# Transformer layer with attention, gated recurrence and 32 top-four routed experts

A Trainium2 kernel in Tile, and a series of changes to it. Each change is traced through the code, then its result is given.

The kernel takes 256 tokens in two 128-row tiles through a layer norm, split-precision input projections, attention and a gated recurrence, an output projection with residual, a second norm with a router, 32 experts and a final norm. PE and SP run in program order under `tc.manual_schedule(engines={ENG.PE, ENG.SP})`, and the vector and scalar engines do so inside two blocks; Tile schedules the rest and makes all semaphores. In the expert loop SP streams weight chunks into rotating slots, PE gathers up to `CAP` tokens with one-hot matrices and multiplies them through the gate-up and down weights, and `combine` adds gated results into `acc`. At the end the four PSUM tiles `fps` collect `acc`, the rest of the held expert pair, the conditional `extra` blocks for overflowing experts and the last pair, and the final norm reads them.

## The inputs

The reference program's inputs, by name, type and shape:

~~~text
x: float32 [1, 256, 1024]
ln0_g: float32 [1024]
ln0_b: float32 [1024]
w_in: float32 [1, 1024, 2560]
conv_w: float32 [1, 4, 512]
conv_b: float32 [1, 512]
w_rg_a: float32 [1, 8, 64, 64]
b_rg_a: float32 [1, 8, 64]
w_rg_x: float32 [1, 8, 64, 64]
b_rg_x: float32 [1, 8, 64]
lru_lambda: float32 [1, 512]
lam_q1: float32 [1, 64]
lam_k1: float32 [1, 64]
lam_q2: float32 [1, 64]
lam_k2: float32 [1, 64]
subln_g: float32 [1, 128]
w_out: float32 [1, 1024, 1024]
ln1_g: float32 [1, 1024]
ln1_b: float32 [1, 1024]
w_router: float32 [1, 1024, 32]
b_router: float32 [1, 32]
w_gu: float32 [1, 32, 1024, 2048]
b_gu: float32 [1, 32, 2048]
w_down: float32 [1, 32, 1024, 1024]
b_down: float32 [1, 32, 1024]
ln2_g: float32 [1, 1024]
ln2_b: float32 [1, 1024]
~~~

## The kernel

This version passes the check below. Parts that the changes do not touch are left out, as marked.

~~~python
import math
from contextlib import ExitStack
import concourse.bass as bass
import concourse.tile as tile
from concourse import mybir
from concourse._compat import with_exitstack
from concourse.masks import make_identity
F32 = mybir.dt.float32
F32R = mybir.dt.float32r
I32 = mybir.dt.int32
AF = mybir.ActivationFunctionType
OP = mybir.AluOpType
AX = mybir.AxisListType
ENG = mybir.EngineType
P = 128
D = 1024
T = 256
NT = T // P
KT = D // P
H = 4
NE = 32
CAP = 64
OCAP = 32
NX = 15
FIXED = 4
WIDE = 12
ALPHA = 2.0 ** 0.25
EPS = 1e-5
LAM_INIT = 0.8 - 0.6 * math.exp(-0.0)
BIG = 1e30
BIGGEST = 3.4028234663852886e38
NW1 = 6
LATE = 21
NPRE = 4
SLOTS = (0, 0, 0, 0, 2, 1, 0, 4, 0, 5)
NH = 6
NU = 4
FIN = (10, 12)
WARM = 9
SB = 4
LOP = ((0, 2, 3), (1, 3), (1, 3), (0, 1, 3), (0, 1, 2, 3), (0, 2), (1,))
RING = 1024
TKW = dict(schedule_with_timeline_sim=True)
GROUPS = [[e, e + 1] for e in range(0, NE, 2)]
@with_exitstack
def trunk(ctx, tc, x, ln0_g, ln0_b, w_in, conv_w, conv_b, w_rg_a, b_rg_a, w_rg_x, b_rg_x,
          lru_lambda, lam_q1, lam_k1, lam_q2, lam_k2, subln_g, w_out, ln1_g, ln1_b,
          w_router, b_router, w_gu, b_gu, w_down, b_down, ln2_g, ln2_b, out):
    nc = tc.nc
    ctx.enter_context(tc.manual_schedule(engines={ENG.PE, ENG.SP}))
    V, A, PE, G, SP = nc.vector, nc.scalar, nc.tensor, nc.gpsimd, nc.sync
    PSUM = bass.MemoryType.PSUM
    keep = ctx.enter_context(tc.tile_pool(name="keep", bufs=1))
    wpool = ctx.enter_context(tc.tile_pool(name="wpool", bufs=NW1, reuse_waits="tile"))
    sb, sa, sr = ExitStack(), ExitStack(), ExitStack()
    pb = sb.enter_context(tc.tile_pool(name="pb", bufs=1, side="right"))
    pr = sr.enter_context(tc.tile_pool(name="pr", bufs=1, side="right"))
    pa = sa.enter_context(tc.tile_pool(name="pa", bufs=1))
    s1p, s2p = ExitStack(), ExitStack()
    psp = s1p.enter_context(tc.tile_pool(name="psp", bufs=4, space=PSUM, side="right"))
    pss = s2p.enter_context(tc.tile_pool(name="pss", bufs=2, space=PSUM))
    wpool2 = []
    def f32(ap):
        return ap.bitcast(F32)
    def ps1(name):
        return psp.tile([P, 512], F32, tag="ps", name=name)
    def ps2(name):
        return pss.tile([P, 2, 512], F32, tag="sc", name=name)
    acc = [keep.tile([P, D], F32, name=f"acc{t}") for t in range(NT)]
    def kunit(t, name, shape=(P, D)):
        return keep.tile(list(shape), F32, tag=f"K{t}", name=name)
    def unit(tag, name, shape=(P, 4, T), dtype=F32):
        return pa.tile(list(shape), dtype, tag=tag, name=name)
    def wtile(name, pool=0):
        return (wpool, *wpool2)[pool].tile([P, 4096], F32, tag=f"w{pool}", name=name)
    def load_in(c, parts=1, between=()):
        src = w_in[0][:, c * 512:(c + 1) * 512].rearrange("(j p) n -> p j n", p=P)
        ws = []
        ww = wtile(f"win{c}").rearrange("p (h j n) -> p h j n", h=2, j=4)
        for h in range(2):
            w = ww[:, h]
            n = 4 // parts
            for i in range(0, 4, n):
                SP.dma_start(w[:, i:i + n], src[:, 4 * h + i:4 * h + i + n])
            ws.append(w)
            for dst, src_s in between if h == 0 else ():
                SP.dma_start(dst, src_s)
        return ws
    def load_out(c):
        ws = []
        ww = wtile(f"wout{c}").rearrange("p (h j n) -> p h j n", h=2, j=2)
        for h in range(2):
            w = ww[:, h]
            o = c * 512 + h * 256
            SP.dma_start(w, w_out[0][o:o + 256, :].rearrange("(j p) n -> p j n", p=P))
            ws.append(w)
        return ws
    def in_pair(c, jp):
        return win[c][jp // 2][:, 2 * (jp % 2):2 * (jp % 2) + 2]
    tmps = [pa.tile([P, 2, T], F32, tag="s", bufs=SB, name=f"xn{k2}") for k2 in range(SB)]
# ... lines 101 to 107 left out
    distm = pa.tile([P, 384], F32, name="distm")
    lamt = pa.tile([1, 6, 64], F32, tag="s", bufs=SB, name="lamt")
    lamr, lam2 = lamt[:, 0:4], lamt[:, 4:6]
    rows_d = pa.tile([16, P], F32, tag="rows", name="rows_d")
    rows_c = pa.tile([32, P], F32, tag="rows", name="rows_c")
    rows_1 = keep.tile([16, P], F32, name="rows_1")
    row_s = pa.tile([1, P], F32, name="row_s")
# ... lines 115 to 125 left out
    for dst, src in ((rows_c[0:16, :], conv_w[0].rearrange("w (b c) -> (w b) c", c=P)),
# ... lines 127 to 129 left out
                     (rows_c[28:32, :], lru_lambda.rearrange("o (b c) -> (o b) c", c=P))):
        SP.dma_start(dst, src)
    G.memset(wg, 0.0)
    wgs = [(wg[g * 64:(g + 1) * 64, i, :, g * 64:(g + 1) * 64],
            w[0].rearrange("(b two) c d -> two c b d", two=2)[g])
           for i, w in enumerate((w_rg_a, w_rg_x)) for g in range(2)]
    win[3] = load_in(3, between=lams4 + wgs)
    for i, r in enumerate((ln1_g, ln1_b)):
        SP.dma_start(rows_1[8 * i:8 * i + 8, :], r[0].rearrange("(k c) -> k c", c=P))
    SP.dma_start(row_s, subln_g)
    win[2] = load_in(2)
    win[4] = load_in(4)
    wout[0] = load_out(0)
    wr = pb.tile([P, KT, NE], F32, name="wr")
    SP.dma_start(wr.rearrange("p (d j) e -> p d (j e)", j=2), w_router[0].rearrange("(d p j) e -> p d (j e)", p=P, j=2))
    br = pb.tile([1, NE], F32, name="br")
    SP.dma_start(br, b_router)
    bgu = pa.tile([P, 2, 512], F32, tag="atto", name="bgu")
    bgs = [keep.tile([P, 512], F32R, name=f"bgu{i}") for i in range(2)]
# ... lines 149 to 154 left out
    W = {}
# ... lines 156 to 158 left out
    def by_register(ex):
        return (w_gu[0][bass.ds(ex, 1)].rearrange("o (d p j) n -> p (o d) (j n)", p=P, j=2),
                w_down[0][bass.ds(ex, 1)].rearrange("o (g b p j) n -> p (o g) b (j n)", g=2, p=P, j=2))
    rows = {}
    def rows_of(e):
        if e not in rows:
            if e < FIXED:
                rows[e] = (w_gu[0, e].rearrange("(d p j) n -> p d (j n)", p=P, j=2),
                           w_down[0, e].rearrange("(g b p j) n -> p g b (j n)", g=2, p=P, j=2))
            else:
                rows[e] = by_register(nc.values_load(who[0][0:1, e:e + 1], engines=[ENG.SP], min_val=0, max_val=NE - 1))
        return rows[e]
# ... lines 171 to 188 left out
    def w_dn(e, m, j, c0, n):
        return W[e, KT + m % 2 * 2 + m // 2][:, j * D + c0:j * D + c0 + n]
    for _ in range(NPRE):
        load_chunk()
    ident = keep.tile([P, P], F32, name="ident")
    make_identity(nc, ident)
    warm = keep.tile([P, 1], F32, name="warm")
    eps_t = keep.tile([P, 1], F32, name="eps_t")
    V.memset(eps_t, EPS)
    zero_t = keep.tile([P, 1], F32, name="zero_t")
    V.memset(zero_t, 0.0)
    A.activation(warm, eps_t, AF.Sqrt)
    ones = keep.tile([P, P], F32, name="ones")
# ... lines 202 to 206 left out
    before = pb.tile([P, P], F32, name="before")
# ... lines 208 to 210 left out
    iota2 = keep.tile([P, 2, CAP], F32, name="iota2")
# ... lines 212 to 214 left out
    def ln_var(st, name, pool):
        mv = pool.tile([P, 2], F32, tag="mv", bufs=2, name=f"mv_{name}")
        V.bn_aggr(mv, st)
        rs = pool.tile([P, 1], F32, tag="rs", bufs=2, name=f"rs_{name}")
        sq[name] = A.activation(rs, mv[:, 1:2], AF.Sqrt, bias=eps_t, scale=1.0)
        return mv, rs
    def ln_finish(st, name, pool):
        mv, rs = ln_var(st, name, pool)
        V.reciprocal(rs, rs)
        return mv, rs
    def split(hi, src, lo, eng=None, act=True):
        if act:
            A.activation(hi, src, AF.Copy)
        else:
            V.tensor_copy(hi, src)
        return (eng or V).tensor_sub(lo, src, f32(hi))
    def bcast_row(ps, rows, j, start=True, stop=True):
        PE.matmul(ps, ident[:16, j:j + 1].to_broadcast([16, P]), rows, start=start, stop=stop, skip_group_check=True)
    def pairs(ap):
        return ap.rearrange("p (d q j) -> p d j q", q=P, j=2)
    def small_transpose(dst, src, ps, rows):
        PE.matmul(ps[:, :rows], src, ident[:rows, :rows], start=True, stop=True)
        V.tensor_copy(dst, ps[:, :rows])
    def pieces(name):
        return [pr.tile([P, 1024], F32R, tag=tag, bufs=n, name=f"{tag}{name}") for tag, n in (("hi", 4), ("lo", 3))]
    halves = {}
    def f32hi(c, jp):
        halves[c, jp] = [t.rearrange("p (j n) -> p j n", j=2) for t in pieces(f"{c}_{jp}")]
        return halves[c, jp][0]
    def split_lo(c, jp):
        hi, lo = halves[c, jp]
        (G if jp in LOP[c] else V).tensor_sub(lo, in_pair(c, jp), f32(hi))
    def split_in(c):
        last = None
        for jp in range(4):
            hi, lo = [t.rearrange("p (j n) -> p j n", j=2) for t in pieces(f"{c}_{jp}")]
            i = split(hi, in_pair(c, jp), lo, G if jp in LOP[c] else V)
            halves[c, jp] = hi, lo
            if jp not in LOP[c]:
                last = i
        return last
    def split_out(c):
        for j in range(4):
            if (c, j) == (1, 3):
                hi = pr.tile([P, 1024], F32R, tag="hi", bufs=4, name="hio1_3")
                lo = keep.tile([P, D], F32R, tag="K1", name="loo1_3")
            else:
                hi, lo = pieces(f"o{c}_{j}")
            split(hi, wout[c][j // 2][:, j % 2], lo, G if j in LOP[5 + c] else V)
            halves[5 + c, j] = hi, lo
    lps = [ps2(f"lnb{i}") for i in range(2)]
    wps = [lps[1][:, i] for i in range(2)]
    def busy(n, ps=None):
        for i in range(n):
            PE.matmul(wps[0][:, :P] if ps is None else ps, ident, ident, start=True, stop=True)
    busy(WARM)
    gb = pa.tile([P, 2, KT], F32, name="gb")
    hold = pr.tile([P, 1024], F32R, tag="hi", bufs=4, name="hold")
    V.memset(f32(hold[:, 0:1]), 0.0)
    xh = pr.tile([P, KT, T], F32R, tag="xh", name="xh")
    pst = [psp.tile([P, 2, T], F32, tag="ps", name=f"xT{k2}") for k2 in range(4)]
    st0 = [pa.tile([P, 2, 6], F32, tag="st", bufs=2, name=f"st0_{t}") for t in range(NT)]
    def stats(t, h):
        V.bn_stats(st0[t][:, h], xt[t][:, h * 512:(h + 1) * 512])
    def rows_n(t, mv, rs):
        V.tensor_scalar(xt[t], xt[t], mv[:, 0:1], rs, op0=OP.subtract, op1=OP.mult)
        for k in range(KT):
            PE.transpose(pst[k // 2][:, k % 2, t * P:(t + 1) * P], xt[t][:, k * P:(k + 1) * P], ident)
    def lnb_rows(i, ks):
        for k in ks:
            bcast_row(lps[i][:, k // 4, k % 4 * P:(k % 4 + 1) * P], rows_d, i * KT + k, k % 4 == 0)
    def scaled(k2):
        tmp = tmps[k2]
        for j in range(2):
            k = 2 * k2 + j
            if k2 % 2 == 0:
                A.activation(tmp[:, j], pst[k2][:, j], AF.Identity, bias=gb[:, 1, k:k + 1], scale=gb[:, 0, k:k + 1])
            else:
                V.tensor_scalar(tmp[:, j], pst[k2][:, j], gb[:, 0, k:k + 1], gb[:, 1, k:k + 1],
                                op0=OP.mult, op1=OP.add)
        if k2 % 2 == 0:
            A.activation(xh[:, 2 * k2:2 * k2 + 2], tmp, AF.Copy)
        else:
            V.tensor_copy(xh[:, 2 * k2:2 * k2 + 2], tmp)
    def rest(k2):
        sl = slice(2 * k2, 2 * k2 + 2)
        return V.tensor_sub(xo[:, sl], tmps[k2], f32(xh[:, sl]))
    with tc.manual_schedule(engines={ENG.DVE, ENG.Activation}):
# ... lines 303 to 308 left out
        stats(1, 1)
        mv1, rs1 = ln_var(st0[1], "ln0_1", pa)
        PE.matmul(wps[1][:, :16], rows_d, ident[:16, :16], start=True, stop=True)
        lnb_rows(0, range(4))
        A.activation(gb.rearrange("p r k -> p (r k)"), wps[1][:, :16], AF.Copy)
        A.activation(f32hi(0, 0), in_pair(0, 0), AF.Copy)
        V.reciprocal(rs1, rs1)
        rows_n(1, mv1, rs1)
        lnb_rows(0, range(4, 8))
        lnb_rows(1, range(8))
        split_lo(0, 0)
        A.activation(f32hi(0, 1), in_pair(0, 1), AF.Copy)
        scaled(1)
        scaled(0)
        rest(0)
        split_lo(0, 1)
        rest(1)
        A.activation(f32hi(0, 2), in_pair(0, 2), AF.Copy)
        split_lo(0, 2)
        scaled(3)
        scaled(2)
        rest(2)
        ln_xo = rest(3)
        ln_hi = A.activation(f32hi(0, 3), in_pair(0, 3), AF.Copy)
        split_lo(0, 3)
    def passes(c, jp, j, k, m):
        hi, lo = halves[c, jp]
        ms = slice(m * P, (m + 1) * P)
        return (hi[:, j, ms], xh[:, k]), (hi[:, j, ms], xo[:, k]), (lo[:, j, ms], xh[:, k])
    def proj(c, ps, ks, ms=(0, 1, 2, 3)):
        for k in ks:
            for m in ms:
                for i, (a, b) in enumerate(passes(c, k // 2, k % 2, k, m)):
                    PE.matmul(ps[m // 2][:, m % 2], a, b, start=k == 0 and m % 2 == 0 and i == 0,
                              stop=k == KT - 1 and i == 2, skip_group_check=True)
    def pj(c):
        return [psp.tile([P, 2, T], F32, tag="ps", name=f"pj{c}_{h}") for h in range(2)]
    with tc.issue_after(ln_hi.ins):
        for i in range(2):
            A.activation(lnb[i].rearrange("p (a b) -> p a b", a=2), lps[i], AF.Copy)
    ps = pj(0)
    proj(0, ps, range(KT))
    for h in range(2):
        A.activation(qT[:, 2 * h:2 * h + 2], ps[h], AF.Copy, scale=0.125)
    lo1 = split_in(1)
    ps = pj(1)
    proj(1, ps, range(KT))
    for h in range(2):
        A.activation(kT[:, 2 * h:2 * h + 2], ps[h], AF.Copy)
    with tc.issue_after(lo1.ins):
        for t in range(NT):
            for n in range(2):
# ... lines 361 to 363 left out
    lams = pa.tile([1, 2], F32, name="lams")
    lam1 = pa.tile([1, 1], F32, name="lam1")
    lam = pa.tile([P, 1], F32, name="lam")
# ... lines 367 to 380 left out
    def scores(h):
# ... lines 382 to 387 left out
        s = pa.tile([P, 2, 384], F32, tag="s", bufs=SB, name=f"s{h}")
# ... lines 389 to 391 left out
        mx = pa.tile([P, 2, 2], F32, tag="mx", bufs=2, name=f"mx{h}")
        zs = pa.tile([P, 2, 2], F32, tag="zs", bufs=2, name=f"zs{h}")
# ... lines 394 to 412 left out
    pc = pa.tile([P, 8, 4], F32, name="pc")
# ... lines 414 to 426 left out
    csp = pa.tile([P, 4], F32, name="csp")
    e1 = pa.tile([P, 4], F32, name="e1")
    s1 = pa.tile([P, 4], F32, name="s1")
    z1 = pa.tile([P, 4], F32, name="z1")
    h1 = pa.tile([P, 4], F32, name="h1")
    ncsp = pa.tile([P, 4], F32, name="ncsp")
# ... lines 433 to 449 left out
    vps = [ps1(f"v{t}") for t in range(NT)]
    def values(ks):
        for k in ks:
            hi, lo = halves[2, k // 2]
            for t in range(NT):
                ts = slice(t * P, (t + 1) * P)
                for i, (a, b) in enumerate(((xh[:, k, ts], hi[:, k % 2]), (xo[:, k, ts], hi[:, k % 2]),
                                            (xh[:, k, ts], lo[:, k % 2]))):
                    PE.matmul(vps[t], a, b, start=k == 0 and i == 0, stop=k == KT - 1 and i == 2)
    def weights_t(h):
        ps = ps1(f"aT{h}")
        for i in range(3):
            PE.transpose(ps[:, i * P:(i + 1) * P], sm[h][:, 0, i * P:(i + 1) * P], ident)
        A.activation(sm[h][:, 1], ps[:, :384], AF.Copy)
# ... lines 464 to 472 left out
    for which, dst, bi in ((0, r_t, 5), (1, i_t, 6)):
        for h in range(2):
            ps = psp.tile([P, 2, T], F32, tag="ps", name=f"gate{which}_{h}")
# ... lines 476 to 499 left out
    two = keep.tile([P, 64], F32, name="two")
# ... lines 501 to 503 left out
    gsub = pa.tile([P, 1], F32, name="gsub")
    gb1 = keep.tile([P, 2, KT], F32, name="gb1")
# ... lines 506 to 515 left out
    ms = pa.tile([P, NT, H], F32, name="ms")
# ... lines 517 to 534 left out
    wrg = pb.tile([P, KT, NE], F32, name="wrg")
    wrb = pb.tile([P, KT, NE], F32, name="wrb")
    wsum = pb.tile([P, 2, NE], F32, name="wsum")
    cwb = pb.tile([P, 2, NE], F32, name="cwb")
# ... lines 539 to 542 left out
    atth = pa.tile([P, 4, T], F32R, tag="atth", name="atth")
    atto = pa.tile([P, 4, T], F32R, tag="atto", name="atto")
# ... lines 545 to 574 left out
    mix = [[ps1(f"mix{t}_{n}") for n in range(2)] for t in range(NT)]
    def out_mm(t, n, h, o, hl, first, last):
        ts, ns = slice(t * P, (t + 1) * P), slice(n * 512, (n + 1) * 512)
        for i, (a, b) in enumerate(((h[:, ts], hl[0][:, ns]), (o[:, ts], hl[0][:, ns]), (h[:, ts], hl[1][:, ns]))):
            PE.matmul(mix[t][n], a, b, start=first and i == 0, stop=last and i == 2)
# ... lines 580 to 583 left out
    def out_rec(t, n, js=range(4)):
        for j in js:
            out_mm(t, n, rech[:, j], reco[:, j], halves[6, j], False, j == 3)
    pgu, begun, picks = [], {}, {}
    sgu, smc = ExitStack(), ExitStack()
    def open_pgu():
        pgu.append(sgu.enter_context(tc.tile_pool(name="pgu", bufs=3, space=PSUM, reuse_waits="tile")))
    swapped = {}
    def at_place(name, e):
        if e >= FIXED:
            return swapped[name]
        return {"pos": posm, "gate": gate, "two": two.rearrange("p (g c) -> p g c", g=2)}[name]
    def begin_gu(e, bs=range(2), pk=None):
        ps = begun.setdefault(e, {})
        if not ps:
            picks[e] = keep.tile([P, 2, CAP], F32R, tag="pick", bufs=2, name=f"pick{e}")
            src = pk[:, :, None] if pk is not None else at_place("two", e)[:, :, e:e + 1]
            A.activation(picks[e], src.to_broadcast([P, 2, CAP]), AF.Copy)
        for b in bs:
            ps[b] = pgu[-1].tile([P, 512], F32, tag="gu", name=f"h{e}_{b}")
            PE.matmul(ps[b], picks[e].rearrange("p g w -> p (g w)"), bgs[b], start=True, stop=False,
                      skip_group_check=True)
    def hint(label, cond):
        tc.mark_branch_hint_location(label, cond, [ENG.PE])
    n1 = [kunit(t, f"n1_{t}") for t in range(NT)]
    rT = pr.tile([P, KT, T], F32, tag="xh", name="rT")
    sel = keep.tile([P, NT, NE], F32, name="sel")
    gate = keep.tile([P, NT, NE], F32, name="gate")
    posm = keep.tile([P, NT, NE], F32, name="posm")
    st1 = [pb.tile([P, 2, 6], F32, tag="st", bufs=2, name=f"st1_{t}") for t in range(NT)]
    def residual(t, n):
        ns = slice(n * 512, (n + 1) * 512)
        V.scalar_tensor_tensor(acc[t][:, ns], acc[t][:, ns], ALPHA, mix[t][n], op0=OP.mult, op1=OP.add)
        V.bn_stats(st1[t][:, n], acc[t][:, ns])
    def rows_t(t, n):
        ps = ps2(f"rT{t}_{n}")[:, 0] if t == 0 else ps1(f"rT{t}_{n}")
        for j in range(4):
            k = n * 4 + j
            PE.transpose(ps[:, j * P:(j + 1) * P], pairs(acc[t])[:, k // 2, k % 2], ident)
        return A.activation(rT[:, n * 4:n * 4 + 4, t * P:(t + 1) * P], ps.rearrange("p (j n) -> p j n", j=4), AF.Copy)
    def logits(t, ps, ks=range(KT)):
        for k in ks:
            PE.matmul(ps, rT[:, k, t * P:(t + 1) * P], wrg[:, k], start=k == 0, stop=k == KT - 1)
    def small(tag, t, n):
        return pb.tile([P, n], F32, tag=tag, bufs=2, name=f"{tag}{t}")
    L, rem = [], []
    def top4(t, ps, mv, rs):
        nm, lb = small("nm", t, 1), small("lb", t, NE)
        m, z = small("m8", t, 8), small("z", t, NE + 4)
        l, r = keep.tile([P, NE + 4], F32, name=f"L{t}"), keep.tile([P, 2], F32, name=f"rem{t}")
# ... lines 634 to 645 left out
    def normal(t, mv, rs, nm=None):
        if nm is None:
            V.tensor_scalar(n1[t], acc[t], mv[:, 0:1], rs, op0=OP.subtract, op1=OP.mult)
        else:
            A.activation(n1[t], acc[t], AF.Identity, bias=nm, scale=rs)
        G.memset(acc[t], 0.0)
# ... lines 652 to 676 left out
    def hot_tile(es, n, tag):
        return keep.tile([P, NT, n], F32, tag=f"S{tag}", name=f"S{es[0]}")
    def hot_rows(S, t, width, pm, eng):
        for i in range(S.shape[-1] // width):
            last = eng.tensor_scalar(S[:, t, i * width:(i + 1) * width], iota2[:, 0, 0:width], pm[:, t, i:i + 1],
                                     None, op0=OP.is_equal)
        return last
    def gather(es, width, pm, eng, tag):
        S = hot_tile(es, len(es) * width, tag)
        for t in range(NT):
            hot_rows(S, t, width, pm, eng)
        return S, [], tag
    def gather_ps(S, ps, k, t, start):
        n = S.shape[-1]
        PE.matmul(ps[:, (k % 4) * n:(k % 4 + 1) * n], pairs(n1[t])[:, k // 2, k % 2], S[:, t],
                  start=start, stop=t == NT - 1, skip_group_check=True)
    def gather_out(S, xg, ps, k):
        n = S.shape[-1]
        o, s = xg[:, k % 4], ps[:, (k % 4) * n:(k % 4 + 1) * n]
        g, b = gb1[:, 0, k:k + 1], gb1[:, 1, k:k + 1]
        if k >= 4:
            V.tensor_scalar(o, s, g, b, op0=OP.mult, op1=OP.add)
        else:
            A.activation(o, s, AF.Identity, bias=b, scale=g)
    def gather_tile(S, tag, half):
        return wk.tile([P, 4, S.shape[-1]], F32, tag=f"xg{tag}", bufs=2 if tag == "o" else 3, name=f"xg{half}")
    def gather_mm(S, xg, tag, half):
        xg.append(gather_tile(S, tag, half))
        ps = mc("xg_ps")
        ks = range(half * 4, half * 4 + 4)
        for k in ks:
            for t in range(NT):
                gather_ps(S, ps, k, t, t == 0)
        for k in ks:
            gather_out(S, xg[half], ps, k)
# ... lines 712 to 714 left out
    px = spx.enter_context(tc.tile_pool(name="px", bufs=1, space=PSUM, reuse_waits="tile"))
    xps = [px.tile([P, 512], F32, name="xg_ps0")] + [ps1("xg_ps1")] * 3
    S0 = hot_tile(GROUPS[0], 2 * CAP, "g")
    def placed(t):
        V.scalar_tensor_tensor(posm[:, t], pos[t], 1.0, sel[:, t], op0=OP.add, op1=OP.mult)
        return hot_rows(S0, t, CAP, posm, V)
# ... lines 721 to 731 left out
    cnt = keep.tile([P, NE], F32, name="cnt")
# ... lines 733 to 737 left out
    wk = loop.enter_context(tc.tile_pool(name="wk", bufs=2, side="right", reuse_waits="tile"))
# ... lines 739 to 745 left out
    for i in range(5):
        wpool2.append(ctx.enter_context(tc.tile_pool(name=f"wpool{i + 2}", bufs=1, reuse_waits="tile")))
        if i == 2:
            bd = wpool2[2].tile([P, 2 * D], F32, name="bd")
# ... lines 750 to 755 left out
    pdn = loop.enter_context(tc.tile_pool(name="pdn", bufs=1, space=PSUM, reuse_waits="tile", side="right"))
    pmc = [smc.enter_context(tc.tile_pool(name="pmc", bufs=3, space=PSUM, reuse_waits="tile", side="right"))]
    def mc(name):
        return pmc[-1].tile([P, 512], F32, tag="gu", name=name)
    def gu_mm(e, xg, o, mid=None):
        if e not in begun or len(begun[e]) < 2:
            begin_gu(e, [b for b in range(2) if b not in begun.get(e, {})])
        ps = begun.pop(e)
        order = [(k, b) for k in range(KT - 2) for b in range(2)]
        order += [(k, b) for b in range(2) for k in range(KT - 2, KT)]
        for i, (k, b) in enumerate(order):
            if mid:
                mid(i)
            for g in range(2):
                c0 = g * D + b * 512
                PE.matmul(ps[b][g * CAP:(g + 1) * CAP], xg[k // 4][:, k % 4, o:o + CAP],
                          W[e, k][:, c0:c0 + 512],
                          start=False, stop=k == KT - 1, skip_group_check=True)
        return ps
    def swiglu(e, ps, b, g):
        ns = slice(b * 256, (b + 1) * 256)
        l = wk.tile([P, 256], F32, tag="l", name=f"l{e}")
        s = wk.tile([P, 256], F32, tag="sg", name=f"sg{e}")
        V.tensor_scalar(g[:, ns], ps[b][:, 0::2], 7.0, None, op0=OP.min)
        A.activation(s, g[:, ns], AF.Sigmoid, scale=1.702)
        V.tensor_scalar(l, ps[b][:, 1::2], 7.0, -7.0, op0=OP.min, op1=OP.max)
        V.scalar_tensor_tensor(l, l, 1.0, g[:, ns], op0=OP.add, op1=OP.mult)
        V.tensor_mul(g[:, ns], l, s)
    def act_t(e, g, b, at):
        ps = mc(f"actT_ps{e}")
        gj = g[:, b * 256:(b + 1) * 256].rearrange("p (u j) -> p j u", j=2)
        for j in range(2):
            PE.transpose(ps[:, j * P:(j + 1) * P], gj[:, j], ident)
        A.activation(at, ps[:, :2 * P].rearrange("p (c n) -> p c n", c=2), AF.Copy)
    def gtile(e):
        return wk.tile([P, 512], F32, tag="g", bufs=1, name=f"g{e}")
    def down_mm(e, at, ps, c):
        b, g = c // 2, c % 2
        for j in range(2):
            for n in range(2):
                gs = slice((n + e) % 2 * CAP, (n + e) % 2 * CAP + CAP)
                PE.matmul(ps[n][gs], at[:, 2 * b + j, g * CAP:(g + 1) * CAP], w_dn(e, 2 * g + b, j, n * 512, 512),
                          start=c + j == 0, stop=c + j == 4, skip_group_check=True)
    def dtiles(e):
        return [pdn.tile([P, 512], F32, tag=f"dn{n}", name=f"y{e}_{n}") for n in range(2)]
    def ytile(e, n):
        return wk.tile([P, 512], F32, tag=f"y{n}", bufs=1, name=f"ysb{e}_{n}")
    def gate_rows(e):
        sg = wk.tile([P, NT, 3 * CAP], F32, tag="sgate", bufs=1, name=f"sgate{e}")
        for i in range(3):
            for t in range(NT):
                o = e + i % 2
                G.tensor_scalar(sg[:, t, i * CAP:(i + 1) * CAP], iota2[:, 0], at_place("pos", e)[:, t, o:o + 1],
                                at_place("gate", e)[:, t, o:o + 1], op0=OP.is_equal, op1=OP.mult)
        return sg
    def gate_t(e, sg):
        ps = mc(f"gt_ps{e}").rearrange("p (n t) -> p n t", n=2)
        for n in range(2):
            for t in range(NT):
                PE.transpose(ps[:, n, t * P:(t + 1) * P], sg[:, t, n * CAP:n * CAP + P], ident)
        gt = wk.tile([P, 2, T], F32, tag="gtT", bufs=1, name=f"gtT{e}")
        A.activation(gt, ps, AF.Copy)
        return gt
    def combine(t, n, y, gt, pp):
        PE.matmul(pp, gt[:, n, t * P:(t + 1) * P], y, start=True, stop=True)
        ns = slice(n * 512, (n + 1) * 512)
        V.tensor_add(acc[t][:, ns], acc[t][:, ns], pp)
    star = wk.tile([P, NE], F32, tag="star", bufs=1, name="star")
    start = wk.tile([P, NE], F32, tag="start", bufs=1, name="start")
    upto = wk.tile([P, NE], F32, tag="upto", bufs=1, name="upto")
    posx = wk.tile([P, NT, NE], F32, tag="posx", bufs=1, name="posx")
    todo_x = wk.tile([1, NX + 1], I32, tag="todo_x", bufs=1, name="todo_x")
    def plan():
        def tmp(n=1):
            return wk.tile([P, n, NE], F32, tag="l", bufs=2, name="tmp")
        m8 = wk.tile([P, 8], F32, tag="mx", bufs=1, name="m8")
# ... lines 832 to 838 left out
        lst = wk.tile([1, NE + 1], F32, tag="pm", name="lst")
        t0 = tmp()[:1, 0]
        V.tensor_scalar(t0, it, -1.0, float(WIDE + 1), op0=OP.mult, op1=OP.add)
        V.tensor_mul(t0, t0, star[:1])
        V.scalar_tensor_tensor(lst[:, :NE], it, -1.0, t0, op0=OP.add, op1=OP.add)
        t0 = tmp()[:1, 0]
        V.tensor_mul(t0, it, star[:1])
        V.tensor_reduce(lst[:, NE:], t0, axis=AX.X, op=OP.add)
        V.tensor_scalar(lst[:, WIDE:WIDE + 1], lst[:, NE:], -1.0, None, op0=OP.add)
        V.tensor_copy(lst[:, NE:], m8[:1, 0:1])
        who.append(wk.tile([1, NE + 1], I32, tag="who", bufs=1, name="who"))
        V.tensor_copy(who[0], lst)
        sw = star[:, None, :].to_broadcast([P, 2, NE])
        for name in ("pos", "gate", "two"):
            src = at_place(name, 0)
            dst = swapped[name] = wk.tile([P, 2, NE], F32, tag=f"{name}_s", bufs=1, name=f"{name}_s")
            d = tmp(2)
            V.tensor_sub(d, src[:, :, WIDE:WIDE + 1].to_broadcast([P, 2, NE]), src)
            V.tensor_mul(d, d, sw)
            V.tensor_add(dst, src, d)
# ... lines 859 to 861 left out
    def plan_rest():
        xs = wk.tile([P, NE], F32, tag="sg", name="xs")
        past = wk.tile([P, NE], F32, tag="l", bufs=2, name="past")
# ... lines 865 to 874 left out
        le = wk.tile([1, NX, NE], F32, tag="l", bufs=2, name="le")
        lst = wk.tile([1, NX + 1], F32, tag="pm", name="lst")
        V.tensor_tensor(le, upto[:1, None, :].to_broadcast([1, NX, NE]),
                        iota2[:1, 0, :NX, None].to_broadcast([1, NX, NE]), op=OP.is_lt)
        V.tensor_copy(lst[:, 0:1], upto[:1, NE - 1:])
        V.tensor_reduce(lst[:, 1:], le, axis=AX.X, op=OP.add)
        V.tensor_scalar(lst[:, 1:], lst[:, 1:], float(NE - 1), None, op0=OP.min)
        V.tensor_copy(todo_x, lst)
    def extra(i):
        key = f"x{i}"
        gu, down = by_register(nc.values_load(todo_x[0:1, i + 1:i + 2], engines=[ENG.SP], min_val=0, max_val=NE - 1))
        for h in range(NH):
            w = wtile(f"w{key}_{h}", SLOTS[nchunk[0] % len(SLOTS)] if i == 0 else (2, 1, 4, 5)[(6 * i + h) % 4])
            nchunk[0] += 1
            if h < NU:
                SP.dma_start(w, gu[:, h])
                for j in range(2):
                    W[key, 2 * h + j] = w[:, j * 2 * D:(j + 1) * 2 * D]
            else:
                for g in range(2):
                    c = KT + 2 * (h - NU) + g
                    W[key, c] = w[:, g * 2 * D:(g + 1) * 2 * D]
                    SP.dma_start(W[key, c], down[:, g, h - NU])
        m = wk.tile([P, NE], F32, tag="mx", bufs=1, name=f"m{key}")
        V.tensor_scalar(m, upto, float(i), None, op0=OP.is_gt)
        V.scalar_tensor_tensor(m, start, float(i), m, op0=OP.is_le, op1=OP.mult)
        pm, gm = [wk.tile([P, NT], F32, tag=tag, bufs=1, name=f"{tag}{key}") for tag in ("pmx", "gmx")]
        for dst, src in ((pm, posx), (gm, gate)):
            tmp = wk.tile([P, NT, NE], F32, tag="l", bufs=2, name=f"t{key}")
            V.tensor_mul(tmp, src, m[:, None, :].to_broadcast([P, NT, NE]))
            V.tensor_reduce(dst, tmp, axis=AX.X, op=OP.add)
        V.tensor_scalar(pm, pm, -float(i * CAP), None, op0=OP.add)
        tmp = wk.tile([P, 2, NE], F32, tag="l", bufs=2, name=f"p{key}")
        pk = wk.tile([P, 2], F32, tag="pkx", bufs=1, name=f"pk{key}")
        V.tensor_mul(tmp, two.rearrange("p (g c) -> p g c", g=2), m[:, None, :].to_broadcast([P, 2, NE]))
        V.tensor_reduce(pk, tmp, axis=AX.X, op=OP.add)
        S = hot_tile([key], 2 * CAP, "g")[:, :, :CAP]
        sg = wk.tile([P, NT, 2 * CAP], F32, tag="sg", bufs=2, name=f"sgate{key}")
        for t in range(NT):
            V.tensor_scalar(S[:, t], iota2[:, 0], pm[:, t:t + 1], None, op0=OP.is_equal)
            V.tensor_scalar(sg[:, t].rearrange("p (n c) -> p n c", n=2), iota2, pm[:, t:t + 1], gm[:, t:t + 1],
                            op0=OP.is_equal, op1=OP.mult)
        xgt = ytile(key, 0).rearrange("p (h k c) -> p h k c", h=2, k=4)
        xg = [xgt[:, half] for half in range(2)]
        for half in range(2):
            ps = mc("xg_ps")
            ks = range(half * 4, half * 4 + 4)
            for k in ks:
                for t in range(NT):
                    gather_ps(S, ps, k, t, t == 0)
            for k in ks:
                gather_out(S, xg[half], ps, k)
        ps = mc(f"gt_ps{key}")
        for t in range(NT):
            PE.transpose(ps[:, t * P:(t + 1) * P], sg[:, t], ident)
        gt = wk.tile([P, T], F32, tag="gto", bufs=1, name=f"gtT{key}")
        A.activation(gt, ps[:, :T], AF.Copy)
        begin_gu(key, pk=pk)
        h = gu_mm(key, xg, 0)
        g = gtile(key)
        for b in range(2):
            swiglu(key, h, b, g)
        at = wk.tile([P, 4, P], F32, tag="actT", bufs=1, name=f"actT{key}")
        for b in range(2):
            act_t(key, g, b, at[:, 2 * b:2 * b + 2])
        ps = mc(f"y{key}")
        for c in range(4):
            b, g = c // 2, c % 2
            for j in range(2):
                for n in range(2):
                    PE.matmul(ps[n * CAP:(n + 1) * CAP], at[:, 2 * b + j, g * CAP:(g + 1) * CAP],
                              w_dn(key, 2 * g + b, j, n * 512, 512),
                              start=c + j == 0, stop=c + j == 4, skip_group_check=True)
        y = ytile(key, 1)
        A.activation(y, ps, AF.Copy)
        for t in range(NT):
            for n in range(2):
                ns = slice(n * CAP, (n + 1) * CAP)
                PE.matmul(fps[t][n], gt[ns, t * P:(t + 1) * P], y[ns], start=False, stop=True, skip_group_check=True)
    wide = {}
    def at_wide(label, *parts):
        with tc.If(wide["n"] > CAP, preferred_fallthrough_block=True, label=label):
            for part in parts:
                part()
    def wide_begin():
        e = WIDE
        pm = wk.tile([P, NT, 1], F32, tag="pm", name="pmw")
# ... lines 962 to 965 left out
        sg = wk.tile([P, NT, P], F32, tag="sg", name="sgatew")
# ... lines 967 to 974 left out
        gt = wk.tile([P, T], F32, tag="gto", bufs=1, name="gtTw")
        A.activation(gt, ps[:, :T], AF.Copy)
        pick = wk.tile([P, 2, P], F32R, tag="l", name="pickw")
# ... lines 978 to 984 left out
    def wide_mm(d):
        for k in (2 * d, 2 * d + 1):
            for g in range(P // OCAP):
                PE.matmul(wide["h"][g * OCAP:(g + 1) * OCAP], wide["xg"][k // 4][:, k % 4], W[WIDE, k][:, g * 512:(g + 1) * 512],
                          start=False, stop=k == KT - 1, skip_group_check=True)
    def wide_act():
        wide["g"] = wk.tile([P, 256], F32, tag="go", bufs=1, name="gw")
        swiglu("w", [wide["h"]], 0, wide["g"])
    def wide_down():
        ng, n = P // OCAP, 256
        ao = wk.tile([P, 2, P], F32, tag="l", name="actTw")
# ... lines 996 to 1002 left out
        y = wk.tile([P, n], F32, tag="l", name="yw")
        A.activation(y, ps[:, :n], AF.Copy)
        for g in range(ng):
# ... lines 1006 to 1010 left out
            for t in range(NT):
                V.tensor_add(acc[t][:, ns], acc[t][:, ns], pp[:, t])
    def extras(n, i=0):
        with tc.If(n > i, preferred_fallthrough_block=True, label=f"extra{i}"):
            extra(i)
            if i < NX - 1:
                extras(n, i + 1)
    where = {e: (i, j) for i, g in enumerate(GROUPS) for j, e in enumerate(g)}
    xgs = {0: (S0, [xg0], "g")}
    def need(i, eng, half):
        if i < len(GROUPS):
            es = GROUPS[i]
            if i not in xgs:
                xgs[i] = gather(es, CAP, at_place("pos", es[0])[:, :, es[0]:es[-1] + 1], eng, "g")
            gather_mm(*xgs[i], half)
    def start_acc(n):
        w = bd
        ns = slice(n * 512, (n + 1) * 512)
        gT = wk.tile([NE + 1, T], F32, tag="l", name=f"gT{n}")
# ... lines 1030 to 1050 left out
    def ahead(e, h):
        while nchunk[0] < min(len(seq), NH * e + h + len(SLOTS)):
            load_chunk()
    def first(e, mid=None):
        gi, gj = where[e]
        ps = gu_mm(e, xgs[gi][1], gj * CAP, mid)
        ahead(e, NU)
        g = gtile(e)
        for b in range(2):
            swiglu(e, ps, b, g)
        return g
    def finish(t):
        if pend:
            for n in range(2):
                combine(t, n, pend[0][n], pend[1], mc(f"cb{e}_{n}"))
    pend = None
    for e in range(NE - 1):
        if e == WIDE:
            at_wide("wide", wide_begin)
        g = first(e, lambda i: (e == 0 and i == 6 and need(0, V, 1),
                                e == WIDE and i in (4, 8, 12) and at_wide(f"wide{i}", lambda: wide_mm(i // 4 - 1))))
        if e == WIDE:
            at_wide("wide16", lambda: wide_mm(3), wide_act)
        if e == 1:
            plan()
        if e == FIXED:
            plan_rest()
        if e == WIDE - 1:
            wide["n"] = nc.values_load(who[0][0:1, NE:NE + 1], engines=[ENG.PE, ENG.DVE, ENG.Activation],
                                       min_val=0, max_val=T)
        finish(e % 2)
        if e % 2 == 0:
            sg = gate_rows(e)
        else:
            gt = gate_t(e, sg)
        at = wk.tile([P, 4, P], F32, tag="actT", bufs=1, name=f"actT{e}")
        for b in range(2):
# ... lines 1088 to 1096 left out
        if e < NE - 2:
            for j in range(4):
                down_mm(e, at, ps, j)
            if e == WIDE:
                at_wide("wide_down", wide_down)
            ahead(e, NH)
        if e % 2:
            pend = [ytile(e, n) for n in range(2)], gt
            for n in range(2):
                A.activation(pend[0][n], ps[n], AF.Copy)
    smc.close()
    sgu.close()
    pgu.append(loop.enter_context(tc.tile_pool(name="pend", bufs=2, space=PSUM, reuse_waits="tile")))
    pmc.append(pgu[-1])
    pfin = loop.enter_context(tc.tile_pool(name="pfin", bufs=1, space=PSUM, reuse_waits="tile"))
    fps = [[pfin.tile([P, 512], F32, tag=f"fin{t}_{n}", name=f"fin{t}_{n}") for n in range(2)] for t in range(NT)]
    def fin(t, a, b, ns=range(2), start=False, stop=False):
        for n in ns:
            PE.matmul(fps[t][n], a if a is ident else a[:, n, t * P:(t + 1) * P],
                      b[n] if a is not ident else b[:, n * 512:(n + 1) * 512],
                      start=start, stop=stop, skip_group_check=True)
    todo = [lambda t=t, n=n: fin(t, ident, acc[t], (n,), True) for t in range(NT) for n in range(2)]
    todo += [lambda n=n: fin(1, pend[1], pend[0], (n,)) for n in range(2)]
    e = NE - 1
    nx = nc.values_load(todo_x[0:1, 0:1], engines=[ENG.PE, ENG.DVE, ENG.Activation, ENG.SP], min_val=0, max_val=NX)
    hint("extra0", nx > 0)
    g = first(e, lambda i: i in FIN and todo.pop(0)())
    down_mm(e - 1, at, ps, 0)
    todo.pop(0)()
    gt = gate_t(e, sg)
    at2 = wk.tile([P, 4, P], F32, tag="xgg", bufs=3, name=f"actT{e}")
    for b in range(2):
        act_t(e, g, b, at2[:, 2 * b:2 * b + 2])
    for j in range(1, 4):
        down_mm(e - 1, at, ps, j)
        if todo:
            todo.pop(0)()
    extras(nx)
    for j in range(4):
        down_mm(e, at2, ps, j)
    of = out.rearrange("b (t p) d -> p (b t) d", p=P)
    y = [ytile(e, n) for n in range(2)]
    A.activation(y[0], ps[0], AF.Copy)
    V.tensor_copy(y[1], ps[1])
    for t in range(NT):
        fin(t, gt, y, stop=True)
    lnw = wtile("lnc", 5)
    lnc = [lnw[:, i * D:(i + 1) * D] for i in range(2)]
    for i, row in enumerate((ln2_g, ln2_b)):
        SP.dma_start(lnc[i], row.to_broadcast([P, D]))
    st2 = [wk.tile([P, 2, 6], F32, tag="st2", name=f"st2_{t}") for t in range(NT)]
    def scaled_rows(t, n):
        ns = slice(n * 512, (n + 1) * 512)
        mv, rs = ln2[t]
        V.scalar_tensor_tensor(acc[t][:, ns], fps[t][n], mv[:, 0:1], lnc[0][:, ns], op0=OP.subtract, op1=OP.mult)
        V.scalar_tensor_tensor(acc[t][:, ns], acc[t][:, ns], rs, lnc[1][:, ns], op0=OP.mult, op1=OP.add)
    with tc.manual_schedule(engines={ENG.DVE, ENG.Activation}):
        A.activation(warm, eps_t, AF.Sqrt)
# ... lines 1155 to 1163 left out
        nm = wk.tile([P, 1], F32, bufs=1, name="nm")
# ... lines 1165 to 1179 left out
_INS = ['x', 'ln0_g', 'ln0_b', 'w_in', 'conv_w', 'conv_b', 'w_rg_a', 'b_rg_a', 'w_rg_x', 'b_rg_x',
        'lru_lambda', 'lam_q1', 'lam_k1', 'lam_q2', 'lam_k2', 'subln_g', 'w_out', 'ln1_g', 'ln1_b',
        'w_router', 'b_router', 'w_gu', 'b_gu', 'w_down', 'b_down', 'ln2_g', 'ln2_b']
_OUTS = [((1, 256, 1024), 'float32')]
def kernel(**inputs):
# ... lines 1185 to 1191 left out
    for name in _INS:
        a = _np.ascontiguousarray(inputs[name])
        arrays[f"in_{name}_dram"] = a
        args.append(nc.dram_tensor(f"in_{name}_dram", a.shape, _mybir.dt.from_np(a.dtype), kind="ExternalInput").ap())
    for i, (shape, dtype) in enumerate(_OUTS):
        dt = _mybir.dt.from_np(_np.dtype(dtype))
        args.append(nc.dram_tensor(f"out_{i}_dram", shape, dt, kind="ExternalOutput").ap())
# ... lines 1199 to 1203 left out
~~~

## The check

Each version is built for the chip and then run in the instruction-level simulator with its race detector on. The run must end, and the outputs must be finite and agree with the reference within bounds. A version can fail by a data race (a PSUM bank conflict among them), a semaphore race, a deadlock, NaN or inf, wrong values, a read of memory that it has not written, or a refusal by the build. The simulator fills memory that was never written with NaN and refuses most reads of bytes that still belong to an earlier tile. Tile gives a tile its slot at its first write; tiles of one tag take their slots in the order in which the code first writes them, while other ready work may be reordered; a deadlock over slots is found when the kernel is built.

## Change 1, to the kernel above

~~~diff
--- before.py
+++ after.py
@@ -884,7 +884,7 @@
         key = f"x{i}"
         gu, down = by_register(nc.values_load(todo_x[0:1, i + 1:i + 2], engines=[ENG.SP], min_val=0, max_val=NE - 1))
         for h in range(NH):
-            w = wtile(f"w{key}_{h}", SLOTS[nchunk[0] % len(SLOTS)] if i == 0 else (2, 1, 4, 5)[(6 * i + h) % 4])
+            w = wtile(f"w{key}_{h}", SLOTS[nchunk[0] % len(SLOTS)] if i == 0 else 0)
             nchunk[0] += 1
             if h < NU:
                 SP.dma_start(w, gu[:, h])
@@ -914,9 +914,9 @@
             V.tensor_scalar(S[:, t], iota2[:, 0], pm[:, t:t + 1], None, op0=OP.is_equal)
             V.tensor_scalar(sg[:, t].rearrange("p (n c) -> p n c", n=2), iota2, pm[:, t:t + 1], gm[:, t:t + 1],
                             op0=OP.is_equal, op1=OP.mult)
-        xgt = ytile(key, 0).rearrange("p (h k c) -> p h k c", h=2, k=4)
-        xg = [xgt[:, half] for half in range(2)]
+        xg = []
         for half in range(2):
+            xg.append(gather_tile(S, "g", f"{key}_{half}"))
             ps = mc("xg_ps")
             ks = range(half * 4, half * 4 + 4)
             for k in ks:
@@ -927,7 +927,7 @@
         ps = mc(f"gt_ps{key}")
         for t in range(NT):
             PE.transpose(ps[:, t * P:(t + 1) * P], sg[:, t], ident)
-        gt = wk.tile([P, T], F32, tag="gto", bufs=1, name=f"gtT{key}")
+        gt = wk.tile([P, 2, T], F32, tag="gtT", bufs=1, name=f"gtT{key}")[:, 0]
         A.activation(gt, ps[:, :T], AF.Copy)
         begin_gu(key, pk=pk)
         h = gu_mm(key, xg, 0)
@@ -945,7 +945,7 @@
                     PE.matmul(ps[n * CAP:(n + 1) * CAP], at[:, 2 * b + j, g * CAP:(g + 1) * CAP],
                               w_dn(key, 2 * g + b, j, n * 512, 512),
                               start=c + j == 0, stop=c + j == 4, skip_group_check=True)
-        y = ytile(key, 1)
+        y = ytile(key, 0)
         A.activation(y, ps, AF.Copy)
         for t in range(NT):
             for n in range(2):
~~~

The change gives the tiles of `extra` other slots: later weights in pool 0, `xg` in tag `xgg`, `gt` in tag `gtT`, and `y` in tag `y0`. Two things are to be checked: whether `xgg` has two slots free while `at2` is still to be read, and whether the single `gtT` slot is free when `extra` writes it, given the later `fin(t, gt, y, stop=True)`.

`at2` holds one of three `xgg` slots until `down_mm(e, at2, ps, j)`, which stands after `extras(nx)`. The block nests 15 `extra` bodies with two `gather_tile` calls each, 30 tiles rotating over three slots. A conditional block is scheduled as one unit, so here all three slots that its body rotates through must be free at its start; two are. The one `gtT` slot holds expert 31's `gt` until `fin(t, gt, y, stop=True)`, also after the block. Both places fail.

The weights are met first, because `extra` opens with its `wtile` loop. At `NH = 6` chunks per expert, expert 31's down weights are chunks 190 and 191, `SLOTS[0]` and `SLOTS[1]`, both pool 0. They are read by that same later `down_mm`, so four of `NW1 = 6` slots are free.

Block 0 starts at chunk 192 and takes `SLOTS[2]` to `SLOTS[7]`, three in pool 0; fourteen more blocks take 84. These 87 tiles need all six slots. The block waits for two slots, they wait for `down_mm`, and PE's fixed order puts `down_mm` behind the block: deadlock.

Verdict: it deadlocks.

Result: the version deadlocked.

~~~text
DeadlockException: Deadlock detected!
Tile wx0_0_5965 (needed by I-5954, BassTileConditionalBlock from kernel.py::1014) is waiting for a slot of tag 'w0' of pool 'wpool' (bufs=6); only 2 of that tag's slots are held (by we31_4_5789, we31_5_5792), but this control-flow block can't start until as many are free as its body uses.
If the tiles on a line above must be live at the same time, raise bufs= for their tag or give some of them another tag.
  line 1199, in kernel: with _tile.TileContext(nc, **TKW) as tc:
~~~

## Change 2, to the kernel above

~~~diff
--- before.py
+++ after.py
@@ -38,7 +38,7 @@
 FIN = (10, 12)
 WARM = 9
 SB = 4
-LOP = ((0, 2, 3), (1, 3), (1, 3), (0, 1, 3), (0, 1, 2, 3), (0, 2), (1,))
+LOP = ((3,), (1, 3), (1, 3), (0, 1, 3), (0, 1, 2, 3), (0, 2), (1,))
 RING = 1024
 TKW = dict(schedule_with_timeline_sim=True)
 GROUPS = [[e, e + 1] for e in range(0, NE, 2)]
@@ -134,6 +134,8 @@
             w[0].rearrange("(b two) c d -> two c b d", two=2)[g])
            for i, w in enumerate((w_rg_a, w_rg_x)) for g in range(2)]
     win[3] = load_in(3, between=lams4 + wgs)
+    for i, r in enumerate((ln0_g, ln0_b)):
+        SP.dma_start(lnb[i], r.rearrange("(o c) -> o c", o=1).to_broadcast([P, D]))
     for i, r in enumerate((ln1_g, ln1_b)):
         SP.dma_start(rows_1[8 * i:8 * i + 8, :], r[0].rearrange("(k c) -> k c", c=P))
     SP.dma_start(row_s, subln_g)
@@ -1063,11 +1065,14 @@
         if pend:
             for n in range(2):
                 combine(t, n, pend[0][n], pend[1], mc(f"cb{e}_{n}"))
+    def held(t, n):
+        combine(t, n, pend[0][n], pend[1], mc(f"cb{NE - 2}_{t}_{n}"))
     pend = None
     for e in range(NE - 1):
         if e == WIDE:
             at_wide("wide", wide_begin)
         g = first(e, lambda i: (e == 0 and i == 6 and need(0, V, 1),
+                                e == NE - 2 and i in (5, 7, 9, 11) and held(i // 4 - 1, i % 4 // 2),
                                 e == WIDE and i in (4, 8, 12) and at_wide(f"wide{i}", lambda: wide_mm(i // 4 - 1))))
         if e == WIDE:
             at_wide("wide16", lambda: wide_mm(3), wide_act)
@@ -1078,7 +1083,8 @@
         if e == WIDE - 1:
             wide["n"] = nc.values_load(who[0][0:1, NE:NE + 1], engines=[ENG.PE, ENG.DVE, ENG.Activation],
                                        min_val=0, max_val=T)
-        finish(e % 2)
+        if e < NE - 2:
+            finish(e % 2)
         if e % 2 == 0:
             sg = gate_rows(e)
         else:
@@ -1110,27 +1116,23 @@
     pmc.append(pgu[-1])
     pfin = loop.enter_context(tc.tile_pool(name="pfin", bufs=1, space=PSUM, reuse_waits="tile"))
     fps = [[pfin.tile([P, 512], F32, tag=f"fin{t}_{n}", name=f"fin{t}_{n}") for n in range(2)] for t in range(NT)]
-    def fin(t, a, b, ns=range(2), start=False, stop=False):
-        for n in ns:
-            PE.matmul(fps[t][n], a if a is ident else a[:, n, t * P:(t + 1) * P],
-                      b[n] if a is not ident else b[:, n * 512:(n + 1) * 512],
-                      start=start, stop=stop, skip_group_check=True)
-    todo = [lambda t=t, n=n: fin(t, ident, acc[t], (n,), True) for t in range(NT) for n in range(2)]
-    todo += [lambda n=n: fin(1, pend[1], pend[0], (n,)) for n in range(2)]
+    def fin(t, a, b):
+        for n in range(2):
+            PE.matmul(fps[t][n], a[:, n, t * P:(t + 1) * P], b[n], start=False, stop=True, skip_group_check=True)
+    for t in range(NT):
+        for n in range(2):
+            A.activation(fps[t][n], acc[t][:, n * 512:(n + 1) * 512], AF.Copy)
     e = NE - 1
     nx = nc.values_load(todo_x[0:1, 0:1], engines=[ENG.PE, ENG.DVE, ENG.Activation, ENG.SP], min_val=0, max_val=NX)
     hint("extra0", nx > 0)
-    g = first(e, lambda i: i in FIN and todo.pop(0)())
+    g = first(e)
     down_mm(e - 1, at, ps, 0)
-    todo.pop(0)()
     gt = gate_t(e, sg)
     at2 = wk.tile([P, 4, P], F32, tag="xgg", bufs=3, name=f"actT{e}")
     for b in range(2):
         act_t(e, g, b, at2[:, 2 * b:2 * b + 2])
     for j in range(1, 4):
         down_mm(e - 1, at, ps, j)
-        if todo:
-            todo.pop(0)()
     extras(nx)
     for j in range(4):
         down_mm(e, at2, ps, j)
@@ -1139,7 +1141,7 @@
     A.activation(y[0], ps[0], AF.Copy)
     V.tensor_copy(y[1], ps[1])
     for t in range(NT):
-        fin(t, gt, y, stop=True)
+        fin(t, gt, y)
     lnw = wtile("lnc", 5)
     lnc = [lnw[:, i * D:(i + 1) * D] for i in range(2)]
     for i, row in enumerate((ln2_g, ln2_b)):
~~~

The change loads `lnb` by DMA, shifts two low-part subtractions, adds the last held pair through `held`, and seeds `fps` with scalar-engine copies of `acc`. Two things are to be checked: whether the four `held` calls add every block of `pend` to `acc` before it is copied, and whether each first `start=False` matmul into `fps` adds to its seed on every element.

The hook calls `held` at `i` = 5, 7, 9 and 11, which gives (0,0), (0,1), (1,0) and (1,1). `finish` is skipped only for `e = 30`, so each block of `pend` enters `acc` once, through `V.tensor_add`. The copies read `acc` later in the code, and Tile orders them behind the adds. This place holds.

The seed is written by `A.activation(fps[t][n], ...)`. The Trainium skill's PSUM page says that scalar-engine writes neither set nor clear `has_written`, and that a matmul without `first_mm` adds where the bit is set and overwrites where it is clear. The bits are those of earlier tenants. `pdn` keeps two of eight banks; `pend`, opened first on `pgu`'s side, takes two of `pgu`'s three; `pfin` gets the third and all three of `pmc`.

In `pmc`, `act_t` transposes expert 30 into columns 0 to 255 after the `held` sums. Each transpose opens its own group and clears the whole bank, so 128 of 512 columns end set. On the other 384 the first `start=False` matmul replaces `acc`, and the final norm reads wrong sums.

Verdict: it gives wrong values.

Result: the version gave wrong values.

~~~text
output 0 (1, 256, 1024): relative error 6.446e-01 (under 2e-2 is asked for); farthest at (0, 11, 910): -0.24166172742843628 for 100.4024429321289
~~~

## Change 3, to the kernel above

~~~diff
--- before.py
+++ after.py
@@ -38,7 +38,7 @@
 FIN = (10, 12)
 WARM = 9
 SB = 4
-LOP = ((0, 2, 3), (1, 3), (1, 3), (0, 1, 3), (0, 1, 2, 3), (0, 2), (1,))
+LOP = ((3,), (1, 3), (1, 3), (0, 1, 3), (0, 1, 2, 3), (0, 2), (1,))
 RING = 1024
 TKW = dict(schedule_with_timeline_sim=True)
 GROUPS = [[e, e + 1] for e in range(0, NE, 2)]
@@ -134,6 +134,8 @@
             w[0].rearrange("(b two) c d -> two c b d", two=2)[g])
            for i, w in enumerate((w_rg_a, w_rg_x)) for g in range(2)]
     win[3] = load_in(3, between=lams4 + wgs)
+    for i, r in enumerate((ln0_g, ln0_b)):
+        SP.dma_start(lnb[i], r.rearrange("(o c) -> o c", o=1).to_broadcast([P, D]))
     for i, r in enumerate((ln1_g, ln1_b)):
         SP.dma_start(rows_1[8 * i:8 * i + 8, :], r[0].rearrange("(k c) -> k c", c=P))
     SP.dma_start(row_s, subln_g)
@@ -228,8 +230,6 @@
         else:
             V.tensor_copy(hi, src)
         return (eng or V).tensor_sub(lo, src, f32(hi))
-    def bcast_row(ps, rows, j, start=True, stop=True):
-        PE.matmul(ps, ident[:16, j:j + 1].to_broadcast([16, P]), rows, start=start, stop=stop, skip_group_check=True)
     def pairs(ap):
         return ap.rearrange("p (d q j) -> p d j q", q=P, j=2)
     def small_transpose(dst, src, ps, rows):
@@ -262,8 +262,7 @@
                 hi, lo = pieces(f"o{c}_{j}")
             split(hi, wout[c][j // 2][:, j % 2], lo, G if j in LOP[5 + c] else V)
             halves[5 + c, j] = hi, lo
-    lps = [ps2(f"lnb{i}") for i in range(2)]
-    wps = [lps[1][:, i] for i in range(2)]
+    wps = [ps2(f"warm{i}")[:, 0] for i in range(2)]
     def busy(n, ps=None):
         for i in range(n):
             PE.matmul(wps[0][:, :P] if ps is None else ps, ident, ident, start=True, stop=True)
@@ -280,9 +279,6 @@
         V.tensor_scalar(xt[t], xt[t], mv[:, 0:1], rs, op0=OP.subtract, op1=OP.mult)
         for k in range(KT):
             PE.transpose(pst[k // 2][:, k % 2, t * P:(t + 1) * P], xt[t][:, k * P:(k + 1) * P], ident)
-    def lnb_rows(i, ks):
-        for k in ks:
-            bcast_row(lps[i][:, k // 4, k % 4 * P:(k % 4 + 1) * P], rows_d, i * KT + k, k % 4 == 0)
     def scaled(k2):
         tmp = tmps[k2]
         for j in range(2):
@@ -309,13 +305,11 @@
         stats(1, 1)
         mv1, rs1 = ln_var(st0[1], "ln0_1", pa)
         PE.matmul(wps[1][:, :16], rows_d, ident[:16, :16], start=True, stop=True)
-        lnb_rows(0, range(4))
         A.activation(gb.rearrange("p r k -> p (r k)"), wps[1][:, :16], AF.Copy)
         A.activation(f32hi(0, 0), in_pair(0, 0), AF.Copy)
         V.reciprocal(rs1, rs1)
         rows_n(1, mv1, rs1)
-        lnb_rows(0, range(4, 8))
-        lnb_rows(1, range(8))
+        busy(4)
         split_lo(0, 0)
         A.activation(f32hi(0, 1), in_pair(0, 1), AF.Copy)
         scaled(1)
@@ -329,7 +323,7 @@
         scaled(2)
         rest(2)
         ln_xo = rest(3)
-        ln_hi = A.activation(f32hi(0, 3), in_pair(0, 3), AF.Copy)
+        A.activation(f32hi(0, 3), in_pair(0, 3), AF.Copy)
         split_lo(0, 3)
     def passes(c, jp, j, k, m):
         hi, lo = halves[c, jp]
@@ -343,9 +337,6 @@
                               stop=k == KT - 1 and i == 2, skip_group_check=True)
     def pj(c):
         return [psp.tile([P, 2, T], F32, tag="ps", name=f"pj{c}_{h}") for h in range(2)]
-    with tc.issue_after(ln_hi.ins):
-        for i in range(2):
-            A.activation(lnb[i].rearrange("p (a b) -> p a b", a=2), lps[i], AF.Copy)
     ps = pj(0)
     proj(0, ps, range(KT))
     for h in range(2):
~~~

The change fills `lnb` by broadcast DMA instead of matmuls and copies, gives `wps` two tiles of its own, and moves two low-part subtractions to the vector engine. Two things are to be checked: whether `lnb[i]` holds its full broadcast row before its first reader runs, and whether the `warm0` and `warm1` tiles keep `busy` from disturbing the `rows_d` transpose that `gb` copies.

The removed copy wrote `lnb[i]` from `lps[i]`, shape `[P, 2, 512]`, so `lnb[i]` is `[P, D]`. `bcast_row` picked row `i * KT + k` of `rows_d` for each 128 columns, which is `ln0_g` or `ln0_b` repeated on all partitions. The new DMA writes the same row to all `[P, D]`, and a DMA source may repeat. It stands earlier in the code than the removed copy, so every reader still follows the writer, and Tile makes each reader wait for the DMA's completion.

`pss` has two `sc` slots of two banks each; `warm0` and `warm1` take one each. `busy(4)` writes `wps[0]`, in `warm0`. The `rows_d` transpose goes to `wps[1][:, :16]`, in `warm1`, and the `gb` copy reads only that, so no `busy` matmul into `wps[0]` touches it.

With `LOP[0] = (3,)`, `split_lo(0, 0)` and `split_lo(0, 2)` run on the vector engine, each after its `f32hi`. The three `lo` slots serve `jp` 0 to 2. The fourth, on GpSimd, waits for k = 0 and 1 of `proj(0, ...)`, which do not need it. No circle forms.

Verdict: it passes the check.

Result: the version passed the check.

## Change 4, to the kernel above

~~~diff
--- before.py
+++ after.py
@@ -945,7 +945,7 @@
                     PE.matmul(ps[n * CAP:(n + 1) * CAP], at[:, 2 * b + j, g * CAP:(g + 1) * CAP],
                               w_dn(key, 2 * g + b, j, n * 512, 512),
                               start=c + j == 0, stop=c + j == 4, skip_group_check=True)
-        y = ytile(key, 1)
+        y = ytile(key, 0)
         A.activation(y, ps, AF.Copy)
         for t in range(NT):
             for n in range(2):
~~~

The change stores the output `y` of `extra` in the slot of tag `y0`, which `xgt` also uses, instead of `y1`. Two things are to be checked: whether every matmul reading `xgt` through `xg` precedes the write of `y` without waiting on it, and whether the `y0` slot passes in order from `pend[0][0]` through all `extra` blocks to the last expert's `y[0]`.

Within one `extra`, `xgt` is filled by `gather_out` and read by `gu_mm(key, xg, 0)`. Its sums feed `swiglu`, then `act_t`, then the matmuls into `ps = mc(f"y{key}")`, and `A.activation(y, ps, AF.Copy)` copies that tile. The write of `y` therefore depends on every read of `xgt`, and none of those reads needs `y`. The `y0` slot goes from `xgt` to `y` with no circle.

Before the block the slot holds `pend[0][0]`, made at `e = 29`. `finish(0)` reads it at `e = 30`, and a `fin(1, pend[1], pend[0], (n,))` in `todo` reads it once more. `todo` has 4 + 2 = 6 entries; `FIN` pops two, the line after `down_mm(e - 1, at, ps, 0)` one, and the loop `range(1, 4)` three. All six stand before `extras(nx)`, so the single slot is free when the block starts.

Inside, each `y` is last read by its own block's matmuls into `fps[t][n]`, after which the next block's `xgt` takes the slot. `y[0]` of expert 31 is written after `extras(nx)` and waits for the last of these. Nothing in the block waits for `y[0]`.

Verdict: it passes the check.

Result: the version passed the check.
